# A change to a kernel

A Trainium2 kernel in raw Bass. Each change is traced through the code before it is run; then its result is given, and at the end why.

## The inputs

From the reference program:

~~~python
D_MODEL = 1024
BATCH = 1
SEQ = 512
DEPTH = 1
HG_WIDTH = D_MODEL // 2
HG_HEAD_DIM = 128
HG_HEADS = HG_WIDTH // HG_HEAD_DIM
ML_WIDTH = D_MODEL - HG_WIDTH
ML_V_DIM = 128
ML_HEADS = ML_WIDTH // ML_V_DIM
ML_QK_DIM = ML_V_DIM // 2
D_MIX = HG_WIDTH + ML_WIDTH
CONV_WIDTH = 4
D_FF = 2816
CHUNK = 64
EPS = 1e-6
SPLIT_SIZES = (HG_WIDTH, HG_WIDTH, HG_WIDTH, HG_WIDTH,
               ML_HEADS * ML_QK_DIM, ML_HEADS * ML_QK_DIM,
               ML_WIDTH, ML_WIDTH,
               ML_HEADS, ML_HEADS)
D_IN = 4 * HG_WIDTH + 2 * ML_HEADS * ML_QK_DIM + 2 * ML_WIDTH + 2 * ML_HEADS
DEPTH_2 = 2
MEM_LEN = 256
SGU_BLOCK = 128
A_GROUPS = 4
A_WIDTH = D_MODEL // 2
A_GROUP_DIM = A_WIDTH // A_GROUPS
POOL_WINDOWS = (2, 4, 8, 16)
B_WIDTH = D_MODEL // 2
B_GROUP_DIM = B_WIDTH // len(POOL_WINDOWS)
C_WIDTH = D_MODEL
CONV_K = 3
XATTN_HEADS = 4
XATTN_HEAD_DIM = D_MODEL // XATTN_HEADS
D_FF_2 = ((8 * D_MODEL // 3 + 127) // 128) * 128
FFN_CONV_K = 3
LN_EPS = 1e-5
def setup_inputs(seed=0):
    out = dict(first_inputs(seed))
    for name, value in second_inputs(seed + 1).items():
        if name != "x":
            out[name + "_2"] = value
    return out
def setup_inputs(seed=0):
    import zlib
    import numpy as np
    out = dict(_drawn_inputs(seed))
    spreads = {}
    factors = {'conv_b': 4.13,
     'sgu_ln_g_2': 6.784,
     'sgu_ln_b_2': 24.619,
     'sgu_b_2': 3.022,
     'ffn_conv_b_2': 8.0,
     'pool_scale_2': 3.492}
    for name, (base, spread) in spreads.items():
        noise = np.random.default_rng([zlib.crc32(name.encode()), seed]).standard_normal(out[name].shape)
        drawn = base * np.exp(spread * noise) if base else spread * noise
        out[name] = __import__('jax').numpy.asarray(drawn.astype(out[name].dtype))
    for name, factor in factors.items():
        out[name] = (out[name] * factor).astype(out[name].dtype)
    return out
~~~

## The kernel

This version passes the check below. Parts that the changes do not touch are left out, as marked.

~~~python
import concourse.bass as bass
from concourse import mybir
from contextlib import ExitStack
P = 128
T = 512
D = 1024
KD = D // P
FF = 2816
KF = FF // P
MEM = 256
NT = T // P
HEADS = 4
CHUNK = 128
FULL = 16 * P
LEVELS = (64, 32, 16, 8, 4, 2, 1)
ALPHA = (2 * 2) ** 0.25
SLOTS = 4
SEVEN0, SEVEN1 = 3, KF
SEVENS = [range(SEVEN0, SEVEN1)] * 4
NTH_SEVEN = {fu: n for n, fu in enumerate((f, u) for f in range(4) for u in SEVENS[f])}
PHASES = [("up0", KF), ("down0", KF // 2), ("mixin", 14), ("mixout", 4), ("up1", KF), ("down1", KF // 2),
          ("ab", 6), ("about", 4), ("kv0", 8), ("q0", 4), ("wo0", 4), ("up2", KF), ("down2", KF // 2),
          ("cin", 12), ("cout", 4), ("kv1", 8), ("q1", 4), ("wo1", 4), ("up3", KF), ("down3", KF // 2)]
OUTS = ["down0", "mixout", "down1", "about", "wo0", "down2", "cout", "wo1", "down3"]
U0, UNITS, IN0, USED0, _u, _in, _used = {}, {}, {}, {}, 0, 0, 0
for _name, _n in PHASES:
    U0[_name], UNITS[_name] = _u, _n
    _u += _n
    if _name in OUTS:
        USED0[_name] = _used
        _used += _n - 1
    else:
        IN0[_name] = _in
        _in += _n
N_UNITS = _u
Y0 = {n: NT * i for i, n in enumerate(OUTS)}
TURN0 = {n: NT * i for i, n in enumerate(["start"] + OUTS)}
RMS_FIRST = {n: NT * i for i, n in enumerate(["down0", "mixout", "down1"])}
RMS_SECOND = {n: NT * i for i, n in enumerate(["start", "down0", "mixout"])}
LN0 = {n: NT * i for i, n in enumerate(["about", "wo0", "down2", "cout", "wo1", "down3"])}
ROWS = ["down0", "mixout", "down1", "about", "wo0", "down2", "cout", "wo1", "down3"]
VECTORS = [("conv_w", 16), ("conv_b", 4), ("ffn_conv_w_2", 2 * 3 * KF), ("ffn_conv_b_2", 2 * KF), ("c_conv_w_2", 24),
           ("pool_scale_2", 4), ("hgrn_norm", 4), ("mlstm_norm", 4)]
VCOL, _c = {}, 0
for _name, _n in VECTORS:
    VCOL[_name] = _c
# ... lines 47 to 54 stand in the diff
           "q1": "cout", "up3": "wo1"}
def build(nc, a):
    f32, f32r, u32 = mybir.dt.float32, mybir.dt.float32r, mybir.dt.uint32
    ACT, ALU, AX = mybir.ActivationFunctionType, mybir.AluOpType, mybir.AxisListType
    V, S, G = nc.vector, nc.scalar, nc.gpsimd
    ctx = ExitStack()
    with ctx:
        KB = 1024
        BASE = 1152
        X0 = 107 * KB
        slab = ctx.enter_context(nc.sbuf_tensor("slab", [P, 57040], f32))
        def at(name, shape, dt, off):
            return nc.alloc_sbuf_tensor_at(name, shape, dt, offset=BASE + int(off))
# ... lines 68 to 74 stand in the diff
        w_hi = at("w_hi", [P, SLOTS, FULL], f32r, X0 + 80 * KB + 512)
        C0 = X0 + 112 * KB + 512
        ident = at("ident", [P, P], f32, C0)
        ones = at("ones", [P, P], f32, C0 + 512)
        vec = at("vec", [P, N_VEC], f32, C0 + 1024)
        C1 = C0 + 1024 + (N_VEC * 4 + 31) // 32 * 32
        small = at("small", [P, 8], f32, C1)
        eps6, eps5, one, primed, eps24 = (small[:, n:n + 1] for n in range(5))
        stat = at("stat", [P, NT, 8], f32, C1 + 32)
        bnl = at("bnl", [P, NT, 12], f32, C1 + 160)
        tri = at("tri", [P, 2, P], f32, C1 + 352)
        A0 = 0
        def arena(name, shape, dt, kb):
            return at(name, shape, dt, A0 + kb * KB)
        h32 = arena("h32", [P, KF, T], f32, 0)
        gate_t = [arena(f"gate_t{n}", [P, T], f32, kb) for n, kb in enumerate((44, 48))]
# ... lines 91 to 99 stand in the diff
        s4_raw = arena("s4_raw", [P, 2, QS], f32, 98.5)
        s4_lo = arena("s4_lo", [P, 2, QS], f32r, 98.5)
        s4_hi = arena("s4_hi", [P, 2, QS], f32r, 102.5)
        h_his = [arena(f"h_hi{f}", [P, 2 * SLOTS, T], f32r, 50.5 - H_AT[f] / KB) for f in range(4)]
        h_los = [arena(f"h_lo{f}", [P, 2 * SLOTS, T], f32r, 66.5 - H_AT[f] / KB) for f in range(4)]
        rows_ab = arena("rows_ab", [P, 2, D], f32, 88.3125)
        ln_u = arena("ln_u", [P, 2, D], f32, 96.3125)
        res = arena("res", [P, 2, D], f32, 0)
        xn = arena("xn", [P, 2, D], f32, 8)
        junk = arena("junk", [P, D], f32, 16)
        gain0 = arena("gain0", [P, KD], f32, 88)
        diag0 = arena("diag0", [P, KD, P], f32, 92)
        logf = arena("logf", [P, NT, T], f32, 0)
        kdec = arena("kdec", [P, NT, T], f32, 0)
        k_tm = arena("k_tm", [P, NT, T], f32, 8)
        states = arena("states", [P, 3, HEADS, P], f32, 8)
        v_tm = arena("v_tm", [P, NT, T], f32, 16)
        lb = arena("lb", [P, 2, T], f32, 24)
        lbt = arena("lbt", [P, 2, T], f32, 28)
        scores = arena("scores", [P, HEADS, T], f32, 24)
        q_fm = arena("q_fm", [P, HEADS, T], f32, 32)
        Gc = arena("Gc", [P, HEADS, T], f32, 40)
        q_dec = arena("q_dec", [P, HEADS, T], f32, 40)
        k_fm = arena("k_fm", [P, HEADS, T], f32, 48)
        sigm = arena("sigm", [P, 2, NT, MEM], f32, 48)
        lev = [arena(f"lev{n}", [P, HEADS, T], f32, kb) for n, kb in enumerate((64, 56, 0))]
        rest_exp = arena("rest_exp", [P, NT, T], f32, 56)
        squares = arena("squares", [P, NT, T], f32, 64)
        scaled = arena("scaled", [P, NT, T], f32, 56)
        mqk = arena("mqk", [P, HEADS, T], f32, 72)
        mv_tm = arena("mv_tm", [P, NT, HEADS, P + 1], f32, 80)
        wg_raw = arena("wg_raw", [P, KD, P], f32, 80)
        wg_hi = arena("wg_hi", [P, KD, P], f32r, 84)
        wg_lo = arena("wg_lo", [P, KD, P], f32r, 88)
        row_i = arena("row_i", [HEADS, T], f32, 88.0625)
        row_b = arena("row_b", [HEADS, T], f32, 90.0625)
        row_t = arena("row_t", [HEADS, T], f32, 92.0625)
        row_em = arena("row_em", [HEADS, T], f32, 94.0625)
        masks = arena("masks", [P, 8, P], u32, 96.3125)
        gbias = arena("gbias", [P, 2], f32, 100.3125)
        ct = arena("ct", [P, 2, NT, HEADS], f32, 100.375)
        mcol = arena("mcol", [P, 4, NT], f32, 100.5)
        hcol = arena("hcol", [P, NT, HEADS], f32, 100.5625)
        g_end = arena("g_end", [P, HEADS * NT], f32, 100.625)
        mtmp = arena("mtmp", [P, T], f32, 100.6875)
        row_nm = arena("row_nm", [HEADS, T], f32, 102.6875)
        sel = arena("sel", [HEADS, HEADS, P], f32, 104.6875)
        hgate = arena("hgate", [P, HEADS, T], f32, 24)
        yh = arena("yh", [P, HEADS, T], f32, 32)
        mgate = arena("mgate", [P, HEADS, T], f32, 48)
        mp = arena("mp", [P, NT * (T + P)], f32, 0)
        msq = arena("msq", [P, T], f32, 16)
        m_hi = arena("m_hi", [P, KD, T], f32r, 56)
        m_lo = arena("m_lo", [P, KD, T], f32r, 32)
        gv = arena("gv", [P, NT, T], f32, 0)
        ug = arena("ug", [P, 4, T], f32, 8)
        PAD = 16
        pool = [arena(f"pool{n}", [P, 4, PAD + T], f32, 16 + 8.5 * n) for n in range(3)]
        ab_rows = arena("ab_rows", [P, 3, T], f32, 42)
        ws_t = arena("ws_t", [P, 4, P], f32, 48)
        pool_w = arena("pool_w", [P, 4, P], f32, 50)
        inv_cnt = arena("inv_cnt", [P, 4, PAD], f32, 52)
        bn = arena("bn", [P, NT, 6], f32, 52.5)
        mv4 = arena("mv4", [P, NT, 2], f32, 53)
        rs4 = arena("rs4", [P, NT], f32, 53.5)
        cc = arena("cc", [P, 2, T], f32, 0)
        ch = arena("ch", [P, 2, T], f32, 4)
        yc = arena("yc", [P, KD, T], f32, 8)
        y_hi = arena("y_hi", [P, KD, T], f32r, 24)
        y_lo = arena("y_lo", [P, KD, T], f32r, 40)
        mem_raw = arena("mem_raw", [P, KD, MEM], f32, 56)
        mem_his = [arena(f"mem_hi{n}", [P, KD, MEM], f32r, 64 + MEM_AT[n] / KB) for n in range(2)]
        mem_los = [arena(f"mem_lo{n}", [P, KD, MEM], f32r, 72 + MEM_AT[n] / KB) for n in range(2)]
        k_hi = arena("k_hi", [P, KD, MEM], f32r, 80.3125)
        k_lo = arena("k_lo", [P, KD, MEM], f32r, 55.8125)
        v_hi = arena("v_hi", [P, 2, D], f32r, 0)
        v_lo = arena("v_lo", [P, 2, D], f32r, 96.5)
        q_hi = arena("q_hi", [P, 4, T], f32r, 8.125)
        q_lo = arena("q_lo", [P, 4, T], f32r, 16.125)
        pe_at = arena("pe_at", [P, 2, NT, MEM], f32, 24.25)
# ... lines 180 to 215 left out
        turned = sem("turned")
        a_hi_tok = sem("a_hi_tok")
# ... lines 218 to 262 left out
        def unit_used(g):
            name = max((n for n, _ in PHASES if U0[n] <= g), key=U0.get)
# ... lines 265 to 289 left out
        def place(name, k):
            return (k + HEADS) % KD if name == "about" else k
# ... lines 292 to 297 left out
        UP_GEN = ("start", "mixout", "wo0", "wo1")
# ... lines 299 to 341 left out
        def high_of(gen):
            return acts[gen][0]
        def low_of(gen):
            return acts[gen][1]
# ... lines 346 to 349 left out
        def turn_bank(name, t):
            return 4 + 2 * (t % 2) if name in ("about", "cout") else 2 * t
        block = ctx.enter_context(nc.Block())
        @block.sync
        def _(sp):
# ... lines 355 to 374 left out
            stream("down0", 0, 4)
            sp.wait_ge(gemm_done, gemm_at("up0", SEVEN1 - 1))
            gain_rows("down0")
            stream("down0", 4)
            stream("mixin", 0, 4)
            for n, (dst, src) in enumerate([(wg_raw[:, :, :], a["w_gates"]), (lbt[:, :, :], a["lb_rows"]),
# ... lines 381 to 388 left out
            stream("down1", 0, 4)
            sp.wait_ge(gemm_done, gemm_at("up1", SEVEN1 - 1))
            gain_rows("down1", 1)
            stream("down1", 4)
            stream("ab", 0, 4)
            for n, (dst, src) in enumerate([(ab_rows[:, :, :], a["ab_rows"]), (ws_t[:, :, :], a["ws_t"]),
# ... lines 395 to 398 left out
            sp.wait_ge(a_lo_tok, TURN0["down1"] + NT)
            gain_rows("about")
            stream("about")
            stream("kv0")
            sp.wait_ge(a_lo_tok, TURN0["about"] + NT)
            gain_rows("wo0")
            stream("q0")
            stream("wo0")
            stream("up2")
            stream("down2", 0, 4)
            sp.wait_ge(gemm_done, gemm_at("up2", SEVEN1 - 1))
            gain_rows("down2")
            stream("down2", 4)
# ... lines 412 to 414 left out
            sp.wait_ge(a_lo_tok, TURN0["down2"] + NT)
            gain_rows("cout")
            stream("cin", 8)
            stream("cout")
            stream("kv1")
            sp.wait_ge(a_lo_tok, TURN0["cout"] + NT)
            gain_rows("wo1")
            stream("q1")
            stream("wo1")
# ... lines 424 to 437 left out
        def _(gp):
            def low_odd(gen, src, hi=a_hi, lo=a_lo):
                for k in (5, 7, 1, 3) if gen == "about" else (1, 3, 5, 7):
                    gp.wait_ge(a_hi_k, hi_at(gen, k))
                    G.tensor_tensor(lo[:, k, :], src(k), hi[:, k, :], ALU.subtract).then_inc(a_odd, 1)
            def rest_weight_sums(f, u):
# ... lines 444 to 446 left out
                at = list(SEVENS[f]).index(u)
                if at >= 2:
                    gp.wait_ge(gemm_done, gemm_at(f"up{f}", SEVENS[f][at - 2], 0))
# ... lines 450 to 452 left out
            def token_sums(f):
                for i, (n, low, op) in enumerate(((0, (0, 0), ALU.subtract), (2, (0, 1), ALU.subtract), (3, (1, 0), ALU.add))):
                    gp.wait_ge(t_step, 3 * f + i + 1)
                    G.tensor_tensor(t_raws[f][:, n, :, :], t_raws[f][:, n, :, :], block_b(low_of(UP_GEN[f]), *low), op).then_inc(t_sum, 1)
# ... lines 457 to 461 left out
            for l, hs in enumerate(LEVELS):
# ... lines 463 to 479 left out
            low_odd("about", lambda k: ug[:, k, :] if k < 4 else pool[1][:, k - 4, PAD:PAD + T])
            low_odd("wo0", lambda k: o32[:, k % 2, :], o_hi, o_lo)
            up(2)
            low_odd("cout", lambda k: yc[:, k, :], y_hi, y_lo)
            low_odd("wo1", lambda k: o32[:, k % 2, :], o_hi, o_lo)
            up(3)
        @block.tensor
        def _(pe):
            mm = nc.tensor.matmul
            def parts_of(name):
                hi, lo = acts[ACTS_OF[name]]
                return (w_hi, hi), (w_lo, hi), (w_hi, lo)
# ... lines 492 to 494 left out
            def feature_tile(name, u, m, cols, b=None):
# ... lines 496 to 498 left out
                for k in range(KD):
                    for j, (w, act_in) in enumerate(parts):
# ... lines 501 to 510 left out
            def product(b, weights, c0, moving, first):
                (w, low), (m_high, m_low) = weights, moving
                for k in range(KD // 2):
                    for i, (st, mv) in enumerate(((w, m_high), (low, m_high), (w, m_low))):
# ... lines 515 to 517 left out
            def b_block(f, k, n):
                hi, lo = acts[UP_GEN[f]]
                return block_b(hi, k, n), block_b(lo, k, n)
            def t_block(f, n):
                return t_his[f][:, n - 1, :, :], t_los[f][:, n - 1, :, :]
# ... lines 523 to 570 left out
            def head_units(name, gen):
                early, late = slice(0, T // 2), slice(T // 2, T)
                pe.wait_ge(a_lo_tok, TURN0[gen] + 2)
                if gen == "start":
# ... lines 575 to 581 left out
                turn(gen, 2)
                pe.wait_ge(w_split, U0[name] + 2)
                feature_tile(name, 1, 0, early)
                turn(gen, 3)
                feature_tile(name, 1, 1, early)
                pe.wait_ge(a_lo_tok, TURN0[gen] + NT)
# ... lines 588 to 590 left out
            def token_tile(name, u, t):
                s, b = (U0[name] + u) % SLOTS, 2 * (u % 2) + t // 2
                c0 = (t % 2) * 256
                for k in range(KD):
                    for j, (w, act_in) in enumerate(parts_of(name)):
# ... lines 596 to 605 left out
            def turn(gen, t):
                src = x if gen not in RMS_SECOND else xn
                row = t if gen not in RMS_SECOND else t % 2
                b = turn_bank(gen, t)
                pe.wait_ge(x_tok, TURN0[gen] + t + 1)
                if gen in ("about", "cout"):
                    pe.wait_ge(y_taken, Y0[gen] + NT)
                    if t >= 2:
                        pe.wait_ge(a_lo_tok, TURN0[gen] + t - 1)
# ... lines 615 to 617 left out
            def rows_part(name, u, t, acts, k_of, first, last):
                s = (U0[name] + u) % SLOTS
                hi, lo = acts
                for r in range(2):
                    k = k_of(u) + r
                    for n in range(2):
                        c0 = r * D + n * T
                        for j, (w, act_in) in enumerate(((w_hi, hi), (w_lo, hi), (w_hi, lo))):
# ... lines 626 to 658 left out
            def last_tile(name):
                n, t = UNITS[name], NT - 1
                h_hi, h_lo = h_his[3], h_los[3]
                for half in range(2):
                    for u in range(n - 3, n):
                        s = (U0[name] + u) % SLOTS
                        for r in range(2):
                            for j, (w, act_in) in enumerate(((w_hi, h_hi), (w_lo, h_hi), (w_hi, h_lo))):
# ... lines 667 to 670 left out
            def mix_out(name):
                def k_of(u):
                    return (2 * u + HEADS) % KD if name == "about" else 2 * u
                def part(u, t):
                    ins = (y_hi, y_lo) if name == "cout" else (a_hi, a_lo)
# ... lines 676 to 682 left out
                order = (2, 3, 0, 1) if name == "cout" else (0, 1, 2, 3)
                for n, half in enumerate((order[:2], order[2:])):
                    for u in range(2):
                        if n == 0:
                            ready(u)
                        for t in half:
                            if u == 0 and t == half[0]:
                                if name == "cout" and n == 1:
                                    pe.wait_ge(*freed("cin", 11))
                                elif name == "about":
# ... lines 693 to 703 left out
            def warm(n):
                for _ in range(n):
# ... lines 706 to 715 left out
            def mlstm_rows():
                pe.wait_ge(SIG["gate_w_lo"], 1)
                pe.wait_ge(*freed("mixin", 6))
                for k in range(KD):
                    for j, (w, act_in) in enumerate(((wg_hi, high_of("down0")), (wg_hi, low_of("down0")), (wg_lo, high_of("down0")))):
# ... lines 721 to 831 left out
            def mixer():
                pe.wait_ge(a_lo_tok, TURN0["down0"] + 2)
                for u in range(2):
                    pe.wait_ge(w_split, U0["mixin"] + u + 1)
                    token_tile("mixin", u, 0)
                    if u:
                        turn("down0", 3)
                    token_tile("mixin", u, 1)
                    if not u:
                        turn("down0", 2)
                for t in (2, 3):
                    pe.wait_ge(a_lo_tok, TURN0["down0"] + t + 1)
# ... lines 844 to 933 left out
            def memory_unit(phase, u):
# ... lines 935 to 937 left out
                if u == 0:
                    pe.wait_ge(SIG["mem_lo_done"], layer + 1)
                    pe.wait_ge(y_taken, Y0[("about", "cout")[layer]] + 2)
                pe.wait_ge(w_split, U0[phase] + u + 1)
                bank_wait(phase, u)
                for m in range(2):
                    for k in range(KD):
                        for j, (w, src) in enumerate(((w_hi, mem_hi), (w_hi, mem_lo), (w_lo, mem_hi))):
# ... lines 946 to 953 left out
            def attention(layer):
# ... lines 955 to 964 left out
                def scores_of(h):
# ... lines 966 to 971 left out
                    for t in range(NT):
                        for d in range(2):
                            for i, (q, k) in enumerate(((q_hi, k_hi), (q_lo, k_hi), (q_hi, k_lo))):
# ... lines 975 to 987 left out
                def values_of(h):
                    b = 2 + 2 * (h % 2)
                    pe.wait_ge(SIG["probs_low"], a0 + h + 1)
                    for d in range(2):
                        for m in range(2):
                            for i, (v, p) in enumerate(((v_hi, p_hi), (v_lo, p_hi), (v_hi, p_lo))):
# ... lines 994 to 1071 left out
            down("down0", 0)
# ... lines 1073 to 1075 left out
            down("down1", 1)
            head_units("ab", "down1")
# ... lines 1078 to 1081 left out
            for layer in range(2):
                name = ("about", "cout")[layer]
                if layer:
                    head_units("cin", "down2")
# ... lines 1086 to 1097 left out
        def _(act):
# ... lines 1099 to 1131 left out
            def take_turned(gen, t):
                act.wait_ge(turned, TURN0[gen] + t + 1)
                S.activation(high_of(gen)[:, :, tok(t)], pair(turn_bank(gen, t)), ACT.Copy).then_inc(a_hi_tok, 1)
# ... lines 1135 to 1154 left out
            def up(f):
# ... lines 1156 to 1159 left out
                for n in range(KF):
# ... lines 1161 to 1188 left out
                    if n < 2:
                        for i in (2 * n, 2 * n + 1):
                            k = (0, 2, 1, 3)[i]
                            act.wait_ge(*((t2_sum, f + 1) if k == 1 else (t_sum, 3 * f + (1, None, 2, 3)[k])))
                            S.activation(t_his[f][:, k, :, :], t_raws[f][:, k, :, :], ACT.Copy).then_inc(t_high, 1)
# ... lines 1194 to 1291 left out
            rms_out("down0", True)
# ... lines 1293 to 1467 left out
            rms_out("down1", False)
# ... lines 1469 to 1495 left out
            for layer in range(2):
# ... lines 1497 to 1517 left out
                end = ("about", "cout")[layer]
# ... lines 1519 to 1585 left out
        def _(dve):
# ... lines 1587 to 1605 left out
            def add_rms(name, t):
# ... lines 1607 to 1611 left out
                V.tensor_tensor(x[:, t, :], x[:, t, :], res[:, t % 2, :],
                                ALU.add).then_inc(x_res if name != "down1" else x_tok, 1)
# ... lines 1614 to 1636 left out
            def last_ln(name):
                t = NT - 1
                halves = slice(0, T), slice(T, D)
                for n, cols in enumerate(halves):
# ... lines 1641 to 1655 left out
            def low_turned(gen, t):
                dve.wait_ge(a_hi_tok, TURN0[gen] + t + 1)
                V.tensor_tensor(low_of(gen)[:, :, tok(t)], pair(turn_bank(gen, t)), high_of(gen)[:, :, tok(t)],
                                ALU.subtract).then_inc(a_lo_tok, 1)
            def token_sums(f, which):
# ... lines 1661 to 1664 left out
                def b(k, n):
                    return tuple(tiles(block_b(part, k, n)) for part in acts[UP_GEN[f]])
                t1, t2, t3, t4 = (tiles(t_raws[f][:, n, :, :]) for n in range(4))
# ... lines 1668 to 1693 left out
            def low_tokens(f, ks):
                for k in ks:
# ... lines 1696 to 1701 left out
                    V.tensor_tensor(t_los[f][:, k, :, :], t_raws[f][:, k, :, :], t_his[f][:, k, :, :], ALU.subtract).then_inc(t_split, 1)
            def hidden_low(f, u):
                dve.wait_ge(h_high, UNITS["down0"] * f + u + 1)
# ... lines 1705 to 1838 left out
            def low_parts(gen, srcs, ks, hi=a_hi, lo=a_lo):
                for k in ks:
                    dve.wait_ge(a_hi_k, hi_at(gen, k))
                    V.tensor_tensor(lo[:, k, :], srcs(k), hi[:, k, :], ALU.subtract).then_inc(a_even, 1)
# ... lines 1843 to 1849 left out
            def mlstm_probs(h):
                for i, s in enumerate((0, 1, 3, 2)):
# ... lines 1852 to 1916 left out
            rms_out("down0", True)
# ... lines 1918 to 2088 left out
            rms_out("down1", False)
# ... lines 2090 to 2134 left out
            low_parts("about", lambda k: pool[1][:, k - 4, PAD:PAD + T], (4, 6))
# ... lines 2136 to 2142 left out
            low_parts("about", lambda k: ug[:, k, :], (0, 2))
            for layer in range(2):
                if layer == 1:
                    ci, cw = U0["cin"], VCOL["c_conv_w_2"]
                    for u in range(12):
# ... lines 2148 to 2160 left out
                        else:
# ... lines 2162 to 2165 left out
                            low_parts("cout", lambda k: yc[:, k, :], (j,), y_hi, y_lo)
# ... lines 2167 to 2170 left out
                end = ("about", "cout")[layer]
# ... lines 2172 to 2255 left out
def kernel(**inputs):
# ... lines 2257 to 2304 left out
    arrays = {
        "w_full": np.concatenate(full),
        "vectors": np.concatenate([vector(i[n]) for n, _ in VECTORS], axis=1),
# ... lines 2308 to 2331 left out
~~~

## The check

Each version is built for the chip and then run in the instruction-level simulator with its race detector on. The run must end, and the outputs must be finite and agree with the reference within bounds. A version can fail by a data race, a semaphore race, a deadlock, NaN or inf, wrong values, a read of memory that it has not written, or a refusal by the build. The simulator fills memory that was never written with NaN and refuses most reads of bytes that still belong to an earlier tile.

## Change 1, to the kernel above

~~~diff
--- before.py
+++ after.py
@@ -47,8 +47,9 @@
     _c += _n
 N_VEC = _c
 GEN = {n: KD * i for i, n in enumerate(["mixout", "about", "wo0", "cout", "wo1"])}
-ACTS_AT = {"start": 64, "down0": 256, "mixout": 128, "down1": 192, "about": 384, "wo0": 256, "down2": 256, "cout": 64, "wo1": 320}
-T_AT = (160, 224, 32, 96)
+ACTS_AT = {"start": (160, 160), "down0": (64, 64), "mixout": (224, 224), "down1": (64, 64), "about": (0, 0),
+           "wo0": (192, 160), "down2": (0, 0), "cout": (0, 0), "wo1": (96, 96)}
+T_AT = ((160, 160), (224, 224), (192, 160), (96, 96))
 H_AT = (32, 96, 160, 224)
 MEM_AT = (320, 320)
 ACTS_OF = {"up0": "start", "mixin": "down0", "up1": "mixout", "ab": "down1", "q0": "about", "up2": "wo0", "cin": "down2",
@@ -68,7 +69,7 @@
         x = at("x", [P, NT, D], f32, X0)
         a_hi = at("a_hi", [P, KD, T], f32r, X0 + 16 * KB)
         a_lo = at("a_lo", [P, KD, T], f32r, X0 + 32 * KB)
-        acts = {gen: tuple(at(f"{part}_{gen}", [P, KD, T], f32r, X0 + (16 + 16 * n) * KB + off) for n, part in enumerate(("hi", "lo")))
+        acts = {gen: tuple(at(f"{part}_{gen}", [P, KD, T], f32r, X0 + (16 + 16 * n) * KB + off[n]) for n, part in enumerate(("hi", "lo")))
                 for gen, off in ACTS_AT.items()}
         raw = at("raw", [P, SLOTS, FULL], f32, X0 + 48 * KB + 512)
         w_lo = at("w_lo", [P, SLOTS, FULL], f32r, X0 + 48 * KB + 512)
@@ -91,9 +92,9 @@
         gate_f = arena("gate_f", [P, T], f32, 46)
         QT = KD // 2 * (T // 2)
         QS = KD // 2 * P
-        t_his = [arena(f"t_hi{f}", [P, 4, KD // 2, T // 2], f32r, 50 + T_AT[f] / KB) for f in range(4)]
-        t_raws = [arena(f"t_raw{f}", [P, 4, KD // 2, T // 2], f32, 66 + T_AT[f] / KB) for f in range(4)]
-        t_los = [arena(f"t_lo{f}", [P, 4, KD // 2, T // 2], f32r, 66 + T_AT[f] / KB) for f in range(4)]
+        t_his = [arena(f"t_hi{f}", [P, 4, KD // 2, T // 2], f32r, 50 + T_AT[f][0] / KB) for f in range(4)]
+        t_raws = [arena(f"t_raw{f}", [P, 4, KD // 2, T // 2], f32, 66 + T_AT[f][1] / KB) for f in range(4)]
+        t_los = [arena(f"t_lo{f}", [P, 4, KD // 2, T // 2], f32r, 66 + T_AT[f][1] / KB) for f in range(4)]
         s23_raw = arena("s23_raw", [P, 2, 2 * QS], f32, 82.5)
         s23_lo = arena("s23_lo", [P, 2, 2 * QS], f32r, 82.5)
         s23_hi = arena("s23_hi", [P, 2, 2 * QS], f32r, 90.5)
~~~

### Trace

1. The diff, hunk by hunk.
- `ACTS_AT` now holds a pair of byte offsets for each generation, one for the high tensor and one for the low tensor. All generations have equal members except `"wo0": (192, 160)`.
- `T_AT` becomes four pairs. All have equal members except `T_AT[2] = (192, 160)`.
- `acts` uses `off[n]`, with n=0 for `hi` and n=1 for `lo`. This moves `hi_*` and `lo_*` in SBUF.
- `t_his` uses `T_AT[f][0]`, while `t_raws` and `t_los` use `T_AT[f][1]`.
- No semaphore, PSUM bank, loop or shape changes.

2. Outer bounds of `acts`. One tensor `[P, KD, T]` of 4-byte elements takes 8·512·4 = 16384 bytes per partition. The high part starts at X0+16 KB+off[0], and `x` ends at X0 + 4·1024·4 = X0+16 KB, so offset 0 touches nothing of `x`. The low part ends at X0+48 KB+off[1]. The largest off[1] is 160, and `raw` and `w_lo` start at X0+48 KB+512. Both outer edges hold. All offsets are multiples of 4, so element alignment holds too.

3. Inner boundary of `acts`. The high part ends at X0+32 KB+off[0] and the low part starts at X0+32 KB+off[1]. With equal members these meet exactly: start 160/160, down0 and down1 64/64, mixout 224/224, wo1 96/96, and 0/0 for about, down2 and cout. For wo0 the high part ends at X0+32 KB+192 and the low part starts at X0+32 KB+160. They share 32 bytes per partition. On the high side these are elements k=7, tokens 504..511. On the low side they are k=0, tokens 0..7.

4. Are those bytes written in both roles? `take_turned` writes `high_of(gen)[:, :, tok(t)]` for all k. Token tile t=3 covers tokens 384..511, so it includes k=7, tokens 504..511. `low_turned` writes `low_of(gen)[:, :, tok(t)]`, and t=0 includes k=0, tokens 0..7. `high_of` and `low_of` take `acts[gen]`, and `UP_GEN[2]` is `"wo0"`, as is `ACTS_OF["up2"]`. Both roles are live for up2.

5. Does anything order them? ACT writes the high tile t=3 after `act.wait_ge(turned, TURN0[gen] + t + 1)`. The printed function holds no wait on a consumer of low tile 0. DVE writes low tile 0 after `a_hi_tok` reaches TURN0+1. A chain from low tile 0 to `turned` for t=3 could exist through PE, which waits `a_lo_tok >= TURN0[gen] + 2` in `head_units`. Such a chain would order the two writes, so the write pair may be ordered. The reads by PE need a separate look.

6. Reads by PE. In `head_units`, after `a_lo_tok` reaches TURN0+2, PE runs tiles over `early`, tokens 0..255, then `turn(gen, 3)`, then `feature_tile(name, 1, 1, early)`, and only then waits for TURN0+NT. `turn(gen, 3)` releases ACT to write high tile 3. The following `feature_tile` reads `w_hi` with the low activations, k=0, tokens 0..255, if it takes the same parts as `parts_of`. For wo0 that read contains the 32 shared bytes, while ACT may be writing them. Nothing printed makes ACT wait for this matmul. The Trainium skill's "The Big Picture" page states that engines run in parallel and synchronize only through semaphores. The call of `head_units` for up2 is left out. That units 0 to 2 lie outside `SEVENS` (SEVEN0 = 3) suggests that up2 starts this way, but does not prove it.

7. Values in any order. If high tile 3 lands after low tile 0, low k=0, tokens 0..7 become leading values of feature block 7, about the size of the activations and not of their rounding rest. Every later product with these lows is wrong for eight tokens. In the opposite order the high part of tokens 504..511 is lost. One region cannot hold both, so the version cannot be right even if every access is ordered.

8. The token sums. `t_his[2]` takes 4·4·256·4 = 16384 bytes from 50 KB+192 and ends at 66 KB+192. `t_raws[2]` and `t_los[2]` start at 66 KB+160. Again 32 bytes are shared: `t_his[2][:, 3, 3, 248..255]` against `t_raws[2][:, 0, 0, 0..7]` and `t_los[2]` at the same place. The other f meet exactly: 160/160, 224/224, 96/96. The largest end of the raws is 82 KB+224, below `s23_raw` at 82.5 KB. The start stays at or above 50 KB+96, past `gate_t1`, which ends at 50 KB.

9. Order there. ACT writes the four high blocks in order k = 0, 2, 1, 3. For k=3 the printed wait is `t_sum >= 3f+3`, which GpSimd raises once `t_step` permits and its own subtraction or addition has finished. No wait on `t_split` stands before the write. DVE's `low_tokens` reads `t_raws[f][:, 0]` and writes `t_los[f][:, 0]`. PE then reads `t_los[2]` block 0 through `t_block`. For ACT's write of `t_his[2]` block 3 the printed lines show only the wait on `t_sum`, which counts Pool sums and not DVE splits. If DVE issues its sums before `low_tokens`, nothing printed orders block 0's split and block 3's copy. The waits of `low_tokens` are left out, but a wait on DVE for block 0 to be high would still not hold ACT back from block 3. In the passing layout no such wait was needed, because the two blocks were disjoint.

10. The remaining moves. `about` now starts exactly on `a_hi` and `a_lo`, which hold the mix_out inputs of the same phase. `turn` waits `y_taken >= Y0[gen] + NT` before the first transpose for about and cout, so ACT's copy comes after every mix_out result was taken. That closes the added overlap. The other generations move by a few hundred bytes inside a region they already shared, and the token waits `a_hi_tok` and `a_lo_tok` are unchanged.

11. Weighing. The 32-byte overlap in wo0 and in f=2 is certain from the arithmetic. It damages values under any order, and at two places nothing printed orders the accesses: PE's early read against ACT's high tile 3, and DVE's split of block 0 against ACT's copy of block 3. With the race detector on, the run should stop at one of these during up2, before the outputs are compared. A refused read of bytes that belong to the other tensor remains the second possibility if left-out waits happen to order everything. The forecast is a data race.

Verdict before the run: it fails with a data race (chance of passing: 3 in 100).

### Result

The version failed with a data race.

~~~text
RaceCondition: Single-core race (core 0)
WRITE(hi_wo0_62) without proper synchronization with prior op READ(lo_wo0_63) which is PE instruction #8138, but this WRITE is only synchronized with PE instructions through #8135.
Prior Instruction I-9828 :  PE Matmult out=[dt.float32@bank_set+1536:[[4096, 128], [1, 256]]] in=[dt.float32r@lo_wo0_63_set:[[4096, 128], [1, 256]], dt.float32r@w_hi_72_set+7168:[[8192, 128], [1, 128]]] start_tensor_calc=False stop_tensor_calc=False tile_size=(128, 128) tile_position=(0, 0) 
Current Instruction I-18198 : ACT Activation wait:S[turned]>=24 out=[dt.float32r@hi_wo0_62_set+384:[[4096, 128], [512, 8], [1, 128]]] in=[dt.float32@bank_set+3072:[[4096, 128], [1, 1024]], 0, 1, 0] func=ActivationFunctionType.Copy  update:S[a_hi_tok]++1
~~~

## Trying a fix

Step 6 found this fault: ACT's I-18198 writes `hi_wo0_62` while PE's #8138 may still read `lo_wo0_63`; ACT's wait covers PE only through #8135. The low offset must reach 192, and step 8's twin in `T_AT[2]` needs the same; 192 keeps the generations' offsets distinct.

~~~diff
--- before.py
+++ after.py
@@ -49,6 +49,6 @@
 GEN = {n: KD * i for i, n in enumerate(["mixout", "about", "wo0", "cout", "wo1"])}
 ACTS_AT = {"start": (160, 160), "down0": (64, 64), "mixout": (224, 224), "down1": (64, 64), "about": (0, 0),
-           "wo0": (192, 160), "down2": (0, 0), "cout": (0, 0), "wo1": (96, 96)}
-T_AT = ((160, 160), (224, 224), (192, 160), (96, 96))
+           "wo0": (192, 192), "down2": (0, 0), "cout": (0, 0), "wo1": (96, 96)}
+T_AT = ((160, 160), (224, 224), (192, 192), (96, 96))
 H_AT = (32, 96, 160, 224)
 MEM_AT = (320, 320)
~~~

Both pairs now meet exactly, at X0+32 KB+192 and at 66 KB+192, so the high write and the low read share no byte. The lows end at X0+48 KB+192, below +512, and the sums at 82 KB+192, below 82.5 KB. The risk is a left-out neighbour that depended on the older offsets, in a later phase that the race hid; the printed token waits make that unlikely. Chance of passing: 88 in 100.

The patched version passed the check.

The pass confirms that meeting edges suffice in the check; the patched version was not run on a chip. The patch cures the fault and adds no order. It gives up the one unequal pair in each table, so every high part and its low part share one offset again; the other new offsets stay. The `T_AT` hunk was not tested alone. "The low offset must reach 192" is too strong: lowering the high one to 160 also closes the overlap. Nor are "the generations' offsets distinct": `down0` and `down1` share 64.

## Why change 1 failed

The rule that decides is the code's byte arithmetic: a high part of 16 KB stays clear of the low part 16 KB after it only while the low offset is at least the high one. Before the change one offset served both, so they met exactly. A chip is harmed too: the engines run in parallel, and even in a fixed order one region cannot hold both values.

The trace in hindsight. The forecast was right. Steps 3 and 6 decided it. Step 2 is false in "The largest off[1] is 160": `mixout` has 224, which still lies below the 512 where `raw` starts.

Step 6 left open whether up2 goes through `head_units`; the message's read and write fit that path. Whether step 9's race over `t_his[2]` block 3 exists rests on left-out waits, and no run showed it. The overlap in step 8 is sure from the arithmetic, and the patched version does not have it: the high part ends at 66 KB + 192, where the raws start.

To carry over. When one shared offset is split into separate offsets for neighbouring buffers, recompute for each pair the end of the first against the start of the second. Where they overlap, ask whether both buffers' values are needed at the same time: if they are, no order of the accesses makes it right. Then look for an access to one, such as a read of the second, that nothing orders against a write of the other.
